# A change to a kernel

A Trainium2 kernel in raw Bass. Each change is traced through the code before it is run; then its result is given, and at the end why.

## The inputs

From the reference program:

~~~python
D_MODEL = 1024
BATCH = 1
SEQ = 256
DEPTH = 1
RET_HEADS = 4
RET_QK_DIM = 128
RET_V_DIM = 256
RET_CHUNK = 128
RET_QK_W = RET_HEADS * RET_QK_DIM
RET_V_W = RET_HEADS * RET_V_DIM
NA_HEADS = 8
NA_HEAD_DIM = 64
NA_W = NA_HEADS * NA_HEAD_DIM
GRID_W = 64
NA_WIN_ROWS = 8
NA_WIN_COLS = 16
NA_Q_BLOCK_COLS = 16
NA_K_BLOCK_COLS = 32
NA_REL_ROWS = 2 * NA_WIN_ROWS - 1
NA_REL_COLS = 2 * NA_WIN_COLS - 1
D_FF = 2816
RMS_EPS = 1e-6
ROPE_BASE = 10000.0
NEG_INF = -1e30
MIX_SPLITS = (RET_QK_W, RET_QK_W, RET_V_W, RET_V_W, NA_W, NA_W, NA_W, D_MODEL, D_MODEL)
MIX_IN_W = sum(MIX_SPLITS)
DEPTH_2 = 2
N_MIXERS = 2
N_MOBA_LAYERS = (DEPTH_2 + 1) // 2
N_DIFF_LAYERS = DEPTH_2 // 2
MOBA_HEAD_DIM = 64
MOBA_HEADS = D_MODEL // MOBA_HEAD_DIM
MOBA_BLOCK = 256
MOBA_TOPK = 3
MOBA_Q_CHUNK = 16
DIFF_HEAD_DIM = 64
DIFF_HEADS = D_MODEL // (2 * DIFF_HEAD_DIM)
DIFF_Q_BLOCK = 128
D_FF_2 = 4 * D_MODEL
ROPE_THETA = 500000.0
MOBA_ROT = MOBA_HEAD_DIM // 4
LN_EPS = 1e-5
def setup_inputs(seed=0):
    out = dict(first_inputs(seed))
    for name, value in second_inputs(seed + 1).items():
        if name != "x":
            out[name + "_2"] = value
    return out
def setup_inputs(seed=0):
    import zlib
    import numpy as np
    out = dict(_drawn_inputs(seed))
    spreads = {}
    factors = {'na_rel_bias': 8.0,
     'ffn2_post_norm': 3.357,
     'diff_lam_q1_2': 5.783,
     'diff_lam_k1_2': 4.168,
     'diff_lam_k2_2': 3.695,
     'diff_subln_g_2': 8.0}
    for name, (base, spread) in spreads.items():
        noise = np.random.default_rng([zlib.crc32(name.encode()), seed]).standard_normal(out[name].shape)
        drawn = base * np.exp(spread * noise) if base else spread * noise
        out[name] = __import__('jax').numpy.asarray(drawn.astype(out[name].dtype))
    for name, factor in factors.items():
        out[name] = (out[name] * factor).astype(out[name].dtype)
    return out
~~~

## The kernel

This version passes the check below. Parts that the changes do not touch are left out, as marked.

~~~python
from contextlib import ExitStack
import math
import numpy as np
import concourse.bass as bass
from concourse import mybir
ALU = mybir.AluOpType
ACT = mybir.ActivationFunctionType
AX = mybir.AxisListType
F32 = mybir.dt.float32
F32R = mybir.dt.float32r
U32 = mybir.dt.uint32
I32 = mybir.dt.int32
# ... lines 13 to 15 left out
D = 1024
# ... lines 17 to 32 left out
NA_H, NA_D = 8, 64
# ... lines 34 to 36 left out
REL_USED = 2 * GRID_R - 1
# ... lines 38 to 70 left out
LATE = (S_MLP1, S_MLP2)
# ... lines 72 to 80 left out
def chunk_bank(b, t, h, c):
    return 2 if b in LATE and (t, h) == (0, 0) and c >= 2 else quarter_bank(b, t, h)
# ... lines 83 to 115 left out
class Steps:
    def __init__(self, sem):
        self.sem, self.n = sem, 0
    def inc(self, ins):
        ins.then_inc(self.sem, 1)
        self.n += 1
    def wait(self, eng):
        eng.wait_ge(self.sem, self.n)
def two_blocks_kernel(nc, d, out):
    with ExitStack() as ctx:
        def sb(name, shape, dt=F32):
            return ctx.enter_context(nc.sbuf_tensor(name, shape, dt))
        def sem(name):
            return ctx.enter_context(nc.semaphore(name))
# ... lines 130 to 182 left out
        ps = ctx.enter_context(nc.psum_tensor("ps", [P, 8 * BANK], F32))
        def bank(b, n=1):
# ... lines 185 to 190 left out
        zt = part(2048, NT * D, NT)
# ... lines 192 to 219 left out
        rel = area[0:REL_USED * NA_H, 11264 - P:11264]
        mod_rows = piece_acc[0:96, 0, 0:P]
        row_a, row_g, row_b = (aux[:, i * D:(i + 1) * D] for i in range(3))
        ffn_hT = [(hT_hi, hT_lo, 0), (hT_hi, hT_lo, 2), (hT2_hi, hT2_lo, 0)]
        mlp_hT = [(hT_hi, hT_lo, 0), (hT2_hi, hT2_lo, 0)]
        turned_hT = [(hT_hi, hT_lo, 0), (hT_hi, hT_lo, 2), (hT2_hi, hT2_lo, 0), (hT2_hi, hT2_lo, 2)]
        turned_lo, turned_sum, turned_sq = part(0, 512, 2), part(512, 512, 2), part(1024, 512, 2)
        relu_t = [aux[:, 1024 + 512 * i:1536 + 512 * i] for i in range(2)]
        rot1 = aux[:, 2048:2304].rearrange("p (c t n) -> p c t n", c=2, t=NT)
        rope1_t = [aux[:, 2304 + 256 * i:2560 + 256 * i] for i in range(4)]
        row_ffn = part(12288, D)
        lam_in, lam_prod = part(4096, 4 * HD, 4), part(4096 + 4 * HD, HD)
        ada_mlp = part(4096, 2 * UNIT)
        squares_of = aux[:, 3584:4096].rearrange("p (t n) -> p t n", t=NT)
        quarter_f32 = [aux[:, 3072:3584], aux[:, 3584:4096]]
        sq_dump = part(0, 4 * BANK, 4)
        w_landed = [sem(f"w_landed{i}") for i in range(RING)]
        w_hi, w_lo, w_used = sem("w_hi"), sem("w_lo"), sem("w_used")
        act_done, hid_done = sem("act_done"), sem("hid_done")
        hidT, hidT_hi, hidT_lo = sem("hidT"), sem("hidT_hi"), sem("hidT_lo")
        up_low, up_sum, up_sq = sem("up_low"), sem("up_sum"), sem("up_squared")
        turned_hi_done, turned_lo_done = sem("turned_hi"), sem("turned_lo")
        part_done = sem("part_done")
        sq_done = sem("sq_done")
        shift_done = sem("shift_done")
        x_quarter, z_quarter = sem("x_quarter"), sem("z_quarter")
        xT_done, xT_out, xT_lo_done = sem("xT_done"), sem("xT_out"), sem("xT_lo_done")
# ... lines 247 to 252 stand in the diff
        ch_act, ch_lo = sem("ch_act"), sem("ch_lo")
        x_new = sem("x_new")
        xsq_done, rstd_x_done = sem("xsq_done"), sem("rstd_x_done")
        proj_out = sem("proj_out")
        rot_done, headT, headT_out = sem("rot_done"), sem("headT"), sem("headT_out")
        mod_landed = [sem("mod_landed0"), sem("mod_landed1")]
        mod_step = sem("mod_step")
        piece_done, mod_sums = sem("piece_done"), sem("mod_sums")
        vec_step, pool_step = sem("vec_step"), sem("pool_step")
        ld_ident, ld_x = sem("ld_ident"), [[sem(f"ld_x{t}{h}") for h in range(2)] for t in range(NT)]
        table_zero, still_zero = sem("table_zero"), sem("still_zero")
        first_landed, first_hi, first_lo = sem("first_landed"), sem("first_hi"), sem("first_lo")
        first_x, first_x_hi = sem("first_x"), sem("first_x_hi")
        ld_gain = sem("ld_gain")
        ld_vec, ld_vec2, ld_const, ld_row, ld_tab = sem("ld_vec"), sem("ld_vec2"), sem("ld_const"), sem("ld_row"), sem("ld_tab")
        vecT, vec_out, c_done = sem("vecT"), sem("vec_out"), sem("c_done")
        small_exp, small_in = sem("small_exp"), sem("small_in")
        exponent_done, decay_done = sem("exponent_done"), sem("decay_done")
        ret_s, ret_p, ret_y, ret_sq, ret_out = (sem("ret_" + n) for n in ("scores", "probs", "sums", "squares", "out"))
        gate_rg, gated, half_merged, merged = sem("gate_rg"), sem("gated"), sem("half_merged"), sem("merged")
        rel_zero, rel_in, rel_out, bias_in = (sem(n) for n in ("rel_zero", "rel_in", "rel_out", "bias_in"))
        at_norm = sem("at_norm")
# ... lines 275 to 285 left out
        def wait_part(eng, s, t, n):
            if (t, n) == (1, 1):
                eng.wait_ge(w_used, LAST_UNIT[s] + 1)
            elif (t, n) == (1, 0) and s in BY_UNIT:
                eng.wait_ge(w_used, LAST_UNIT[s])
            else:
                eng.wait_ge(part_done, PARTS_BEFORE[s] + 2 * t + n + 1)
        def out_part(s, t, n):
            return bank(OUT_BANK[s] + 2 * t + n)
        def tile(t):
            return slice(t * P, (t + 1) * P)
        def half_cols(h):
            return slice(h * BANK, (h + 1) * BANK)
# ... lines 299 to 301 left out
        def _(sp):
            def slot_free(u):
                if u >= RING:
                    sp.wait_ge(w_used, u + 1 - RING)
# ... lines 306 to 372 left out
            def first_half(w, half):
                dst = w_raw[:, 0, :].rearrange("p (k g f) -> p k g f", k=4, g=2)
                w = w.rearrange("(k p) (g f) -> p k g f", p=P, g=2)
                for g in range(2):
                    sp.dma_start(dst[:, 2 * half:2 * half + 2, g, :], w[:, 2 * half:2 * half + 2, g, 0:FF_B])\
                        .then_inc(w_landed[0] if half else first_landed, 16)
            def quarter_in(t, h):
                sp.dma_start(x[:, t, half_cols(h)], d["x"][0, tile(t), half_cols(h)]).then_inc(ld_x[t][h], 16)
# ... lines 381 to 407 left out
            for t in range(NT):
                for h in range(2):
# ... lines 410 to 415 left out
                    sp.dma_start(out[0, tile(t), half_cols(h)], x[:, t, half_cols(h)]).then_inc(stored, 16)
# ... lines 417 to 422 left out
        def _(pe):
# ... lines 424 to 429 left out
            def in_unit(u, lhs, c0, banks, first, last, ch=None, part=False, tiles=range(NT), middle=None):
# ... lines 431 to 433 left out
                for t in tiles:
# ... lines 435 to 442 left out
                    if t == NT - 1:
                        mm.then_inc(w_used, 1)
                    elif part:
                        mm.then_inc(part_done, 1)
            def down_part(u, h, c0, t, n, first, last):
                rhi = hi_w[:, ring_slot(u), :].rearrange("p (k n) -> p k n", k=2)
                rlo = lo_w[:, ring_slot(u), :].rearrange("p (k n) -> p k n", k=2)
                for k in range(2):
                    mm = three(bank(2 * t + n), h[0][:, h[2] + c0 + k, tile(t)], h[1][:, h[2] + c0 + k, tile(t)],
                               rhi[:, k, half_cols(n)], rlo[:, k, half_cols(n)], first and k == 0, last and k == 1)
                return mm
            def down_unit(u, h, c0, first):
# ... lines 455 to 458 left out
                mm.then_inc(w_used, 1)
            def down_tail(s, units, last_T, src, lo_done=hidT_lo):
# ... lines 461 to 470 left out
                for (u, h, c0, b), n in order:
# ... lines 472 to 474 left out
                    if u == units[-1][0]:
                        mm.then_inc(part_done, 1)
                for u, h, c0, b in units:
                    mm = down_part(u, h, c0, 1, 0, False, u == units[-1][0])
                mm.then_inc(part_done, 1)
                for i, (u, h, c0, b) in enumerate(units):
                    down_part(u, h, c0, 1, 1, False, u == units[-1][0]).then_inc(w_used, 1)
                    if src is x and i < 2:
                        x_quarter_T(s + 1, 0, i, src)
                    if src is zt and i >= 1:
                        x_quarter_T(s + 1, 0, i - 1, src)
            def x_quarter_T(b, t, h, src):
                if b == 0:
                    pe.wait_ge(ld_x[t][h], 16)
                elif b - 1 in RMS_STAGES:
                    pe.wait_ge(x_quarter, quarter(b - 1, t, h))
                else:
                    pe.wait_ge(z_quarter, quarter(b - 1 - S_MOBA, t, h))
                for c in range(4):
                    off = first_chunk(c) if (b, t, h) == (0, 0, 0) else quarter_bank(b, t, h) * BANK + c * P
                    mm = pe.transpose(ps[:, off:off + P], src[:, t, (4 * h + c) * P:(4 * h + c + 1) * P], ident[:, :])
                mm.then_inc(xT_done, 1)
            def entry_unit(u, b, t, block, half, between=None):
# ... lines 498 to 511 left out
                if t == NT - 1:
                    mm.then_inc(w_used, 1)
            def late_T(b, pair):
                if pair == 0:
                    pe.wait_ge(z_half, LATE.index(b) + 1)
                else:
                    pe.wait_ge(z_quarter, quarter(b - 1 - S_MOBA, 0, 0))
                for c in (2 * pair, 2 * pair + 1):
                    off = chunk_bank(b, 0, 0, c) * BANK + c * P
                    mm = pe.transpose(ps[:, off:off + P], zt[:, 0, c * P:(c + 1) * P], ident[:, :])
# ... lines 522 to 531 left out
            def first_unit():
# ... lines 533 to 535 left out
                x_quarter_T(0, 1, 0, x)
# ... lines 537 to 544 left out
                pe.wait_ge(w_hi, 1)
                by_high(0, 0, 3)
                x_quarter_T(0, 0, 1, x)
# ... lines 548 to 550 left out
                x_quarter_T(0, 1, 1, x)
# ... lines 552 to 560 left out
                mm.then_inc(w_used, 1)
            def second_unit():
                for t in range(NT):
                    pe.wait_ge(xT_lo_done, entry_quarter(0, t, 1))
                    for k in range(4):
                        if t == 0 and k < 2:
                            pe.wait_ge(first_hi, 4 + k)
                        if t == 0 and k == 2:
                            pe.wait_ge(w_hi, 2)
# ... lines 570 to 576 left out
                mm.then_inc(w_used, 1)
            def entry(u0, b, src):
                def second_tile_T():
                    x_quarter_T(b, 1, 0, src)
                    x_quarter_T(b, 1, 1, src)
                first_three = [(u0, 0, 0), (u0 + 1, 0, 1), (u0 + 2, 1, 0)]
                for u, block, half in first_three:
                    entry_unit(u, b, 0, block, half, second_tile_T if src is zt and block == 1 else None)
                    if src is x and half == 1:
                        second_tile_T()
                for u, block, half in first_three:
                    entry_unit(u, b, 1, block, half)
            def late_entry(u0, b):
                n = LATE.index(b)
                def weights(u):
                    return [w[:, ring_slot(u), :].rearrange("p (k n) -> p k n", k=4) for w in (hi_w, lo_w)]
                def x_high(u, block, half, t, ks, parts=(0, 1)):
                    for k in ks:
                        for part in parts:
                            mm = pe.matmul(bank(4 + 2 * block + t), xT_hi[:, 4 * half + k, tile(t)], weights(u)[part][:, k, :],
                                           start=half == 0 and k == 0 and part == 0, stop=False)
                    return mm
                def x_low(u, block, half, t, ks):
                    for k in ks:
                        mm = pe.matmul(bank(4 + 2 * block + t), xT_lo[:, 4 * half + k, tile(t)], weights(u)[0][:, k, :],
                                       start=False, stop=half == 1 and k == 3)
                    return mm
# ... lines 604 to 614 stand in the diff
                x_high(u0 + 2, 1, 0, 0, (2, 3), (0,))
                pe.wait_ge(xT_lo_done, quarter(b, 0, 0))
                x_low(u0, 0, 0, 0, (2, 3))
# ... lines 618 to 629 stand in the diff
                x_high(u0, 0, 0, 1, range(4))
                pe.wait_ge(xT_lo_done, quarter(b, 1, 0))
                x_low(u0, 0, 0, 1, range(4)).then_inc(w_used, 1)
                pe.wait_ge(xT_lo_done, quarter(b, 1, 1))
                x_high(u0 + 1, 0, 1, 1, range(4))
                x_low(u0 + 1, 0, 1, 1, range(4)).then_inc(w_used, 1)
                x_high(u0 + 2, 1, 0, 1, range(4))
                x_low(u0 + 2, 1, 0, 1, range(4)).then_inc(w_used, 1)
            def transposes(src, col0, n, off0):
                for c in range(n):
                    for t in range(NT):
                        off = off0 + c * SEQ + t * P
                        mm = pe.transpose(ps[:, off:off + P], src[:, t, col0 + c * P:col0 + (c + 1) * P], ident[:, :])
                return mm
            def chunks_of(src, col0, n, off0):
                for c in range(n):
                    transposes(src, col0 + c * P, 1, off0 + c * SEQ).then_inc(chunksT, 1)
            def hidden_T(b, i, chunks):
                pe.wait_ge(hid_done, b + 1)
                transposes(hid, 0, chunks, (4 + 2 * (i % 2)) * BANK).then_inc(hidT, 1)
            def pair_free(b):
                pe.wait_ge(hidT_hi, b - 1)
                pe.wait_ge(hidT_lo, b - 1)
# ... lines 653 to 691 left out
            def mlp(s, u0, b0, t0):
                def up_turned(j):
# ... lines 694 to 710 left out
                    mm.then_inc(w_used, 1)
# ... lines 712 to 718 left out
                    pe.wait_ge(hidT_lo, b0 + 1)
                    down_unit(u0 + 4 + half, mlp_hT[0], 2 * half, half == 0)
                hidden_T(b0 + 1, 1, 4)
                for j in range(2):
                    up_turned(j)
                    pe.wait_ge(hidT_lo, b0 + 2)
                    down_unit(u0 + 7 + 2 * j, mlp_hT[1], 2 * j, False)
                for j in range(2, N_TURN - 2):
                    up_turned(j)
                    down_turned(j - 2)
                up_turned(N_TURN - 2)
                up_turned(N_TURN - 1)
                down_turned(N_TURN - 4)
                down_tail(s, [(u0 + turned_down(j), turned_hT[j % 4], 0, t0 + j) for j in range(N_TURN - 3, N_TURN)],
                          lambda: None, None if s == S_MLP2 else zt, turned_lo_done)
            def proj(u0, pb, b, half, tiles=range(NT)):
                if b >= 2 and half == 0 and 0 in tiles:
                    pe.wait_ge(proj_out, pb + b - 1)
                pair = 4 + 2 * (b % 2)
                in_unit(u0 + 2 * b + half, xT, 4 * half, [pair, pair + 1], half == 0, half == 1, tiles=tiles)
            def idle_products(n):
                for _ in range(n):
# ... lines 741 to 752 stand in the diff
            second_unit()
            for t in range(NT):
                entry_unit(U_FFN1 + 2, 0, t, 1, 0)
            swiglu(S_FFN1, U_FFN1, B_FFN1, None)
            entry(U_MIX, S_MIX, x)
            def ret_scores(h):
                pe.wait_ge(headT_out, 3)
                if h >= 2:
                    pe.wait_ge(ret_p, h - 1)
                for m in range(NT):
                    off = (h % 2) * BANK + m * SEQ
                    mm = pe.matmul(ps[:, off:off + SEQ], kT[:, h, m * P:(m + 1) * P], qT[:, h, :],
                                   start=True, stop=True)
                mm.then_inc(ret_s, 1)
            def ret_outputs(h):
                pe.wait_ge(ret_p, h + 1)
                pe.wait_ge(proj_out, PB_MIX + 5 + h // 2)
                pe.wait_ge(headT_out, 4)
                if h >= 2:
                    pe.wait_ge(ret_out, h - 1)
                for t in range(NT):
                    for m in range(NT):
# ... lines 775 to 858 left out
            for t in range(NT):
                in_unit(u + 7, hT, 0, [5, 7], True, False, tiles=[t])
                in_unit(u + 8, xT, 4, [4, 6], False, True, CH_MERGED, part=True, tiles=[t])
                if t == 1:
                    for h in range(2):
                        x_quarter_T(S_FFN2, 0, h, x)
                in_unit(u + 9, xT, 4, [5, 7], False, True, CH_MERGED, part=True, tiles=[t])
            swiglu(S_FFN2, U_FFN2, B_FFN2, x, (0, PIECES_A))
            def attention(s, u0, pb, hb, ab, ch_o, diff):
# ... lines 868 to 913 left out
                                      moba_probsT[:, e * 3 * P:e * 3 * P + SEQ], start=True, stop=False)
                        for e in range(2):
                            mm = pe.matmul(ps[mine[e], off + P:off + SEQ], v2[:, 1, v_of[e]],
                                           moba_probsT[:, e * 3 * P + SEQ:(e + 1) * 3 * P], start=False, stop=True)
                        mm.then_inc(at_o, 1)
                        return
                    v_of = slice(c * P, c * P + P)
                    pe.matmul(ps[:, off:off + P], diff_probsT[:, 0:P], v2[:, 0, v_of], start=True, stop=True)
                    pe.matmul(ps[:, off + P:off + SEQ], diff_probsT[:, P:2 * P], v2[:, 0, v_of], start=True, stop=False)
                    pe.matmul(ps[:, off + P:off + SEQ], diff_probsT[:, 2 * P:3 * P], v2[:, 1, v_of],
                              start=False, stop=True).then_inc(at_o, 1)
                def outputs_T(pair):
                    pe.wait_ge(at_out, 2 * pair + 2)
                    pe.wait_ge(at_norm, NORMED[pair])
                    if pair < 2:
                        pe.wait_ge(proj_out, pb + 5)
                    else:
                        pe.wait_ge(at_m, ab + 8)
                    chunks_of(o2, 2 * pair * P, 2, PAIR_BANK[pair] * BANK)
                def modulation_rows():
                    pe.wait_ge(mod_fin, 1)
                    pe.transpose(ps[0:64, 3 * BANK:3 * BANK + P], mod_cols[:, 0:64], ident[:, :]).then_inc(mod_T, 1)
                def modulation_rows_2():
# ... lines 937 to 947 stand in the diff
                                   rhi[:, k, :], rlo[:, k, :], False, k == 3)
                    return mm
                entry(u0, s, zt if diff else x)
                do = {"H": heads_T, "S": scores, "W": weights_T, "O": outputs, "T": outputs_T}
                def middle(t):
                    for event in DIFF_MIDDLE[t]:
                        do[event[0]](int(event[1:]))
                for slot, between, events in DIFF_SLOTS if diff else MOBA_SLOTS:
                    if 3 <= slot < 14:
                        for t in range(NT):
                            if slot < 12:
                                proj(u0, pb, slot // 2, slot % 2, tiles=[t])
                            else:
                                n = slot - 12
                                if slot == 12 and t == 0 and diff:
                                    pe.wait_ge(ch_lo, ch_o + 4)
                                if slot == 12 and (t == 1 or not diff):
                                    pe.wait_ge(proj_out, pb + 5 + t)
                                in_unit(u0 + slot, xT if diff else hT, 0, [4 + n, 6 + n], True, False, ch_o, tiles=[t],
                                        middle=middle if diff and slot == 13 else None)
                            if t == 0:
                                for event in between:
                                    do[event[0]](int(event[1:]))
# ... lines 971 to 983 stand in the diff
                    if slot == 3:
                        if not diff:
                            modulation_rows()
                        else:
                            quadrant_sums(PIECES_A, N_PIECE - PIECES_A, 3)
                    if slot == 5 and diff:
                        modulation_rows_2()
            attention(S_MOBA, U_MOBA, PB_MOBA, 4, NA_H, CH_MOBA_O, False)
            mlp(S_MLP1, U_MLP1, B_MLP1, T_MLP1)
            attention(S_DIFF, U_DIFF, PB_DIFF, 8, NA_H + 8, CH_DIFF_O, True)
            mlp(S_MLP2, U_MLP2, B_MLP2, T_MLP2)
        @block.scalar
        def _(act):
            def split_hi(u):
                if u >= N_UNITS:
                    return
                act.wait_ge(w_landed[ring_slot(u)], landed(u))
                act.activation(hi_w[:, ring_slot(u), :], w_raw[:, ring_slot(u), :], ACT.Copy).then_inc(w_hi, 1)
            def split_hi_half(u, h):
                cols = slice(h * UNIT // 2, (h + 1) * UNIT // 2)
                act.wait_ge(w_landed[ring_slot(u)], landed(u))
                ins = act.activation(hi_w[:, ring_slot(u), cols], w_raw[:, ring_slot(u), cols], ACT.Copy)
                if h == 1:
                    ins.then_inc(w_hi, 1)
# ... lines 1008 to 1029 left out
            def late_pair(b, pair):
                scale, offset = aff_a[:, b - S_MOBA, :], aff_b[:, b - S_MOBA, :]
                if pair == 0:
                    act.wait_ge(xT_half, LATE.index(b) + 1)
# ... lines 1034 to 1047 left out
            def root_of(s, t):
                act.wait_ge(var_done, NT * ROOTED.index(s) + t + 1)
                act.activation(root[:, t:t + 1], moments[:, t, 1:2], ACT.Sqrt, bias=ln_eps[:, 0:1]).then_inc(root_done, 1)
            def normalise(s, t):
                act.wait_ge(shift_done, 2 * (s - S_MOBA) + t + 1)
                for h in range(2):
                    z = zt[:, t, half_cols(h)]
                    act.activation(z, z, ACT.Identity, scale=rstd[:, t:t + 1], bias=shift[:, t:t + 1])\
                       .then_inc(z_quarter, 1)
            def out_squares(s, t, n):
                wait_part(act, s, t, n)
                act.activation(sq_dump[:, 2 * t + n, :], out_part(s, t, n), ACT.Square, accum_out=sq[:, t, n:n + 1]).then_inc(sq_done, 1)
            def x_squares(s, t):
                if s >= 0:
                    act.wait_ge(x_quarter, quarter(s, t, 1))
                act.activation(zt[:, t, :], x[:, t, :], ACT.Square, accum_out=sq_x[:, t:t + 1]).then_inc(xsq_done, 1)
# ... lines 1064 to 1079 left out
            def after_ln(s, next_unit):
# ... lines 1081 to 1083 left out
                if b in LATE:
                    act.wait_ge(shift_done, 2 * (s - S_MOBA) + 1)
                    for i in range(2):
                        z = zt[:, 0, i * SEQ:(i + 1) * SEQ]
# ... lines 1088 to 1090 left out
                    z = zt[:, 0, half_cols(1)]
# ... lines 1092 to 1106 left out
            def swiglu(u0, b0, n, between=None):
                def activation(b, i):
                    act.wait_ge(w_used, u0 + 2 if i == 0 else u0 + 3 * i + 1 + (i == N_FF - 1) * -1)
# ... lines 1110 to 1147 left out
            def mlp(u0, b0, t0):
                def activation(b, i):
                    act.wait_ge(w_used, u0 + 2 if i == 0 else u0 + 4 * i)
# ... lines 1151 to 1161 left out
                def low_part(j):
                    act.wait_ge(w_used, u0 + turned_up(j) + 1)
# ... lines 1164 to 1203 left out
            act.wait_ge(first_landed, 32)
# ... lines 1205 to 1208 left out
            for k, done in ((2, first_hi), (3, w_hi)):
# ... lines 1210 to 1217 left out
            act.activation(hi_w[:, 1, UNIT // 2:UNIT], w_raw[:, 1, UNIT // 2:UNIT], ACT.Copy).then_inc(w_hi, 1)
# ... lines 1219 to 1227 left out
            def mix_out(b):
                name, j = MIX_BLOCKS[b]
                act.wait_ge(w_used, U_MIX + 2 * b + 2)
# ... lines 1231 to 1249 left out
            for slot in range(2 * N_MIX):
# ... lines 1251 to 1269 left out
                if slot in (5, 6, 10, 11):
                    h = (5, 6, 10, 11).index(slot)
# ... lines 1272 to 1300 left out
            def attention(u0, pb, hb, ab, ch_o, diff):
                def project_out(b):
                    name, j = QKV_BLOCKS[b]
                    n = 2 * j + (name == "k")
                    act.wait_ge(w_used, u0 + 2 * b + 2)
# ... lines 1306 to 1433 left out
            z = zt[:, 0, half_cols(1)]
# ... lines 1435 to 1437 left out
            act.activation(sq_dump[:, 0, :], zt[:, 1, half_cols(1)], ACT.Square, scale=1.0 / 32.0, bias=last[:, 1:2],
# ... lines 1439 to 1443 left out
        def _(vec):
            steps = Steps(vec_step)
            def then(ins):
                steps.inc(ins)
                steps.wait(vec)
            def split_lo(u):
                if u >= N_UNITS:
                    return
                vec.wait_ge(w_hi, u + 1)
                vec.tensor_tensor(lo_w[:, ring_slot(u), :], w_raw[:, ring_slot(u), :], hi_w[:, ring_slot(u), :].bitcast(F32),
                                  ALU.subtract).then_inc(w_lo, 1)
            def split_lo_half(u, h):
                cols = slice(h * UNIT // 2, (h + 1) * UNIT // 2)
                vec.wait_ge(w_hi, u + 1)
                ins = vec.tensor_tensor(lo_w[:, ring_slot(u), cols], w_raw[:, ring_slot(u), cols],
                                        hi_w[:, ring_slot(u), cols].bitcast(F32), ALU.subtract)
                if h == 0:
                    steps.inc(ins)
                else:
                    steps.wait(vec)
                    ins.then_inc(w_lo, 1)
            def chunk_los(first, n, off, hi, lo, dst0, scale=None):
                for k in range(n):
# ... lines 1467 to 1469 left out
                    if scale is None:
                        ins = vec.tensor_tensor(lo[:, dst0 + k, :], src, h, ALU.subtract)
                    else:
                        ins = vec.scalar_tensor_tensor(out=lo[:, dst0 + k, :], in0=src, scalar=scale[:, k:k + 1],
                                                       in1=h, op0=ALU.mult, op1=ALU.subtract)
                    ins.then_inc(ch_lo, 1)
            def late_split(b, t, h, pair=None):
# ... lines 1477 to 1479 left out
                if pair == 0:
                    vec.wait_ge(xT_hi_pair, LATE.index(b) + 1)
# ... lines 1482 to 1486 left out
                vec.wait_ge(xT_hi_done, 4 * LATE.index(b) + 2 * t + h + 1)
# ... lines 1488 to 1528 left out
            def rms_part(s, row, weight, t, n):
# ... lines 1530 to 1532 left out
                steps.inc(vec.scalar_tensor_tensor(out=zt[:, t, half_cols(n)], in0=out_part(s, t, n), scalar=weight,
                                                   in1=row[:, half_cols(n)], op0=ALU.mult, op1=ALU.mult))
            def rms_finish(s, t):
# ... lines 1536 to 1539 left out
                rsqrt_of(rstd[:, t:t + 1], v)
                for h in range(2):
                    xh = x[:, t, half_cols(h)]
                    vec.scalar_tensor_tensor(out=xh, in0=zt[:, t, half_cols(h)], scalar=rstd[:, t:t + 1], in1=xh,
                                             op0=ALU.mult, op1=ALU.add).then_inc(x_quarter, 1)
            def after_rms(s, next_unit, row, weight):
                b = s + 1
                rms_part(s, row, weight, 0, 0)
                rms_part(s, row, weight, 0, 1)
                rms_finish(s, 0)
                split_lo(next_unit + 2)
                quarter_split(b, 0, 0)
                rms_part(s, row, weight, 1, 0)
                quarter_split(b, 0, 1)
                rms_part(s, row, weight, 1, 1)
                rms_finish(s, 1)
                quarter_split(b, 1, 0)
                quarter_split(b, 1, 1)
                if b in RMS_STAGES:
                    x_factor(s + 2)
                split_lo(next_unit + 3)
            def ln_gated(s, t, h):
                wait_part(vec, s, t, h)
# ... lines 1563 to 1569 stand in the diff
                steps.inc(vec.scalar_tensor_tensor(out=z, in0=x[:, t, half_cols(h)], scalar=ALPHA, in1=z, op0=ALU.mult,
                                                   op1=ALU.add))
            def ln_stats(t, h):
                steps.wait(vec)
                steps.inc(vec.bn_stats(bst[:, t, h, :], zt[:, t, half_cols(h)]))
            def ln_moments(t, h):
                ln_summed(t, h)
                ln_stats(t, h)
            def ln_variance(s, t):
                steps.wait(vec)
                vec.bn_aggr(moments[:, t, :], bst[:, t, :, :].rearrange("p c n -> p (c n)")).then_inc(var_done, 1)
                vec.wait_ge(var_done, NT * ROOTED.index(s) + t + 1)
                steps.inc(vec.tensor_scalar(half_var[:, t:t + 1], moments[:, t, 1:2], -0.5, -0.5 * LN_EPS, ALU.mult, ALU.add))
            def ln_rstd(s, t):
                y, h = newton[:, 2, 3:4], newton[:, 3, 3:4]
                vec.wait_ge(root_done, NT * ROOTED.index(s) + t + 1)
                then(vec.reciprocal(y, root[:, t:t + 1]))
                then(vec.scalar_tensor_tensor(out=h, in0=y, scalar=y, in1=half_var[:, t:t + 1], op0=ALU.mult, op1=ALU.mult))
                then(vec.scalar_tensor_tensor(out=rstd[:, t:t + 1], in0=h, scalar=1.5, in1=y, op0=ALU.add, op1=ALU.mult))
            def ln_part(s, t, h):
                ln_gated(s, t, h)
                ln_moments(t, h)
            def ln_finish(t):
                v = newton[:, 0, 3:4]
                steps.wait(vec)
                then(vec.bn_aggr(moments[:, t, :], bst[:, t, :, :].rearrange("p c n -> p (c n)")))
                then(vec.tensor_scalar(v, moments[:, t, 1:2], 1.0 / K2, LN_EPS / K2, ALU.mult, ALU.add))
                rsqrt_of(rstd[:, t:t + 1], v)
            def ln_shift(t):
                vec.scalar_tensor_tensor(out=shift[:, t:t + 1], in0=moments[:, t, 0:1], scalar=-1.0,
                                         in1=rstd[:, t:t + 1], op0=ALU.mult, op1=ALU.mult).then_inc(shift_done, 1)
            def after_ln(s, next_unit):
                b = s + 1
                ln_part(s, 0, 0)
                ln_part(s, 0, 1)
                ln_variance(s, 0)
                ln_rstd(s, 0)
# ... lines 1607 to 1612 stand in the diff
                    ln_summed(1, 1)
                    late_split(b, 0, 0, 1)
                    ln_stats(1, 1)
                    ln_variance(s, 1)
                    late_split(b, 0, 1)
                    ln_rstd(s, 1)
                    ln_shift(1)
                    split_lo(next_unit + 2)
                    late_split(b, 1, 0)
                    late_split(b, 1, 1)
                else:
                    split_lo(next_unit + 2)
                    ln_part(s, 1, 0)
                    quarter_split(b, 0, 0)
                    ln_gated(s, 1, 1)
                    quarter_split(b, 0, 1)
                    ln_moments(1, 1)
                    ln_variance(s, 1)
                    ln_rstd(s, 1)
                    ln_shift(1)
                    quarter_split(b, 1, 0)
                    quarter_split(b, 1, 1)
                split_lo(next_unit + 3)
            def x_update(s, t):
                vec.wait_ge(z_quarter, quarter(s - S_MOBA, t, 1))
                then(vec.tensor_tensor(x[:, t, :], zt[:, t, :], row_g, ALU.mult))
                vec.tensor_tensor(x[:, t, :], x[:, t, :], row_b, ALU.add).then_inc(x_new, 1)
            def finish():
                def centred(t, h):
                    z = zt[:, t, half_cols(h)]
                    steps.inc(vec.scalar_tensor_tensor(out=z, in0=z, scalar=moments[:, t, 0:1], in1=row_g[:, half_cols(h)],
                                                       op0=ALU.subtract, op1=ALU.mult))
                def shifted(t, h):
                    steps.wait(vec)
                    vec.scalar_tensor_tensor(out=x[:, t, half_cols(h)], in0=zt[:, t, half_cols(h)], scalar=rstd[:, t:t + 1],
                                             in1=row_b[:, half_cols(h)], op0=ALU.mult, op1=ALU.add).then_inc(x_fin, 1)
# ... lines 1649 to 1658 left out
                steps.wait(vec)
                then(vec.bn_aggr(moments[:, 1, :], bst[:, 1, 0, :]))
                vec.tensor_scalar(centre, moments[:, 1, 0:1], -1.0 / 32.0, None, ALU.mult).then_inc(last_centre, 1)
                steps.inc(vec.tensor_scalar(half_mean, moments[:, 1, 0:1], 0.5, None, ALU.mult))
                steps.inc(vec.tensor_scalar(half_var_0, moments[:, 1, 1:2], 0.5, LN_EPS, ALU.mult, ALU.add))
                ln_gated(S_MLP2, 1, 1)
                z = zt[:, 1, half_cols(1)]
                steps.wait(vec)
                vec.scalar_tensor_tensor(out=z, in0=x[:, 1, half_cols(1)], scalar=ALPHA, in1=z, op0=ALU.mult, op1=ALU.add,
                                         accum_out=total_1).then_inc(last_sum, 1)
                vec.wait_ge(last_sum, 1)
                steps.inc(vec.tensor_scalar(distance, total_1, 1.0 / D, half_mean, ALU.mult, ALU.subtract))
                steps.inc(vec.tensor_scalar(moments[:, 1, 0:1], total_1, 1.0 / D, half_mean, ALU.mult, ALU.add))
                steps.wait(vec)
# ... lines 1673 to 1685 left out
                steps.wait(vec)
                for i in range(2):
                    cols = last_cols(i)
                    vec.scalar_tensor_tensor(out=x[:, 1, cols], in0=zt[:, 1, cols], scalar=rstd[:, 1:2], in1=row_b[:, cols],
# ... lines 1690 to 1696 left out
            def piece_half(p, half, buf):
                vec.wait_ge(mod_landed[half], 16 * p + 16)
                acc = piece_acc[:, 0, :]
                for k in range(4):
# ... lines 1701 to 1706 left out
                    else:
                        vec.wait_ge(mod_step, KD * p + c)
                        ins = vec.scalar_tensor_tensor(out=acc, in0=row, scalar=c_act[:, c:c + 1], in1=acc,
# ... lines 1710 to 1716 left out
            def mod_columns(n, b, c0, cols):
                vec.wait_ge(mod_sums, n)
                for g in range(4):
                    rows = slice(32 * g, 32 * g + 32)
                    src = ps[rows, b * BANK:b * BANK + 4 * cols].rearrange("p (c g) -> p c g", g=4)[:, :, g]
                    ins = vec.tensor_tensor(mod_cols[rows, c0:c0 + cols], src, adab_cols[rows, c0:c0 + cols], ALU.add)
                then(ins)
            def swiglu(u0, b0, first, p0, n_pieces, between=None, sums=None):
                def product(b, i):
# ... lines 1726 to 1728 left out
                    for t in range(NT):
                        off = (4 + 2 * (i % 2) + t) * BANK + FF_B
                        ins = vec.scalar_tensor_tensor(out=hid[:, t, 0:FF_B], in0=ps[:, off:off + FF_B],
# ... lines 1732 to 1892 left out
            for c in range(2):
                steps.inc(vec.tensor_scalar(hi[:, c, :], first[c], f1[:, c:c + 1], None, ALU.mult))
            steps.wait(vec)
# ... lines 1896 to 1905 left out
            for c in (0, 1):
                steps.inc(vec.tensor_scalar(hi[:, c, :], second[c], f1[:, c:c + 1], None, ALU.mult))
            steps.wait(vec)
            low_part(lo[:, 0, :], second[0], 0, hi[:, 0, :])
            low_part(lo[:, 1, :], second[1], 1, hi[:, 1, :]).then_inc(first_x, 1)
            for c in (2, 3):
                steps.inc(vec.tensor_scalar(hi[:, c, :], second[c], f1[:, c:c + 1], None, ALU.mult))
            steps.wait(vec)
            low_part(lo[:, 2, :], second[2], 2, hi[:, 2, :]).then_inc(xT_out, 1)
            low_part(lo[:, 3, :], second[3], 3, hi[:, 3, :]).then_inc(xT_lo_done, 1)
            vec.wait_ge(w_hi, 1)
# ... lines 1917 to 1921 left out
            vec.wait_ge(w_hi, 2)
# ... lines 1923 to 1933 left out
            for slot in range(2 * N_MIX):
# ... lines 1935 to 1960 left out
                if slot in (2, 4):
# ... lines 1962 to 1965 left out
                    for t in range(NT):
# ... lines 1967 to 1975 left out
                        ins = vec.tensor_tensor(b, tm[2], tm[3], ALU.add)
# ... lines 1977 to 1992 left out
                if slot in (5, 6, 10, 11):
                    h = (5, 6, 10, 11).index(slot)
# ... lines 1995 to 2026 left out
            for n in range(2):
                vec.wait_ge(w_used, u + n + 1)
# ... lines 2029 to 2033 left out
            def merge(n):
                vec.wait_ge(w_used, u + 4 + 2 * n)
# ... lines 2036 to 2047 left out
            after_rms(S_MIX, U_FFN2, row_a, 1.0)
            swiglu(U_FFN2, B_FFN2, 0, PIECES[0], PIECES[1], sums=first_modulation)
            after_rms(S_FFN2, U_MOBA, row_ffn, 0.5)
            def attention(u0, pb, hb, ab, ch_o, diff):
# ... lines 2052 to 2086 left out
                def combine(c):
# ... lines 2088 to 2095 left out
                    for t, cols in enumerate([slice(0, P), slice(P, 3 * P)]):
                        ins = vec.scalar_tensor_tensor(out=probs_w[:, cols], in0=probs[c % 2][:, 3 * P:6 * P][:, cols],
# ... lines 2098 to 2100 left out
                def shares(c):
# ... lines 2102 to 2106 left out
                    for t, cols in enumerate([slice(0, P), slice(P, 3 * P)]):
                        n = (t + 1) * P
                        ins = vec.tensor_tensor(both[:, :, cols], both[:, :, cols],
# ... lines 2110 to 2159 left out
                for slot, between, events in ATTENTION:
# ... lines 2161 to 2171 left out
                    if slot in (2, 4, 8):
                        rotate((2, 4, 8).index(slot))
# ... lines 2174 to 2223 left out
                    scores(5)
                    split_lo(u0 + 15)
                    scores(6)
                    shares(5)
                    outputs(4)
                    shares(6)
                    scores(7)
                    shares(7)
                    outputs(5)
                    split_lo(u0 + 16)
                    outputs(6)
                    split_lo(u0 + 17)
                    outputs(7)
            attention(U_MOBA, PB_MOBA, 4, NA_H, CH_MOBA_O, False)
            after_ln(S_MOBA, U_MLP1)
            mlp(U_MLP1, B_MLP1, T_MLP1, S_MOBA, PIECES[0] + PIECES[1])
            after_ln(S_MLP1, U_DIFF)
            attention(U_DIFF, PB_DIFF, 8, NA_H + 8, CH_DIFF_O, True)
            after_ln(S_DIFF, U_MLP2)
            mlp(U_MLP2, B_MLP2, T_MLP2, S_DIFF)
            finish()
        @block.gpsimd
# ... lines 2246 to 2254 stand in the diff
                pool.dma_start(dst, src.to_broadcast([P, D])).then_inc(ld_row, 16)
            ada = [d["ada_w_2"][layer].rearrange("(k p) n -> p k n", p=P) for layer in range(2)]
            def modulation(p0, n, buf):
                for p in range(p0, p0 + n):
                    layer, i = p // (N_PIECE // 2), p % (N_PIECE // 2)
                    for half in range(2):
                        if p >= 1:
                            pool.wait_ge(mod_step, KD * (p - 1) + 4 * half + 4)
                        dst = buf[:, half * UNIT:(half + 1) * UNIT].rearrange("p (k n) -> p k n", k=4)
                        pool.dma_start(dst, ada[layer][:, 4 * half:4 * half + 4, i * BANK:(i + 1) * BANK])\
                            .then_inc(mod_landed[half], 16)
            pool.wait_ge(w_lo, AHEAD)
            const(decay[:, 0:RET_H], d["ret_decay_fwd"].to_broadcast([P, RET_H]))
            const(decay[:, RET_H:2 * RET_H], d["ret_decay_bwd"].to_broadcast([P, RET_H]))
            for i, name in enumerate(("diff_lam_q1_2", "diff_lam_k1_2", "diff_lam_q2_2", "diff_lam_k2_2")):
                const(lam_in[:, i, :], d[name].to_broadcast([P, HD]))
            const(subln[:, :], d["diff_subln_g_2"].to_broadcast([P, P]))
            const(na_mask[:, :], d["na_mask"])
            const(quad[:, :], d["quad"])
            vector(later_rows[0:32, :], d["ln_g_2"].rearrange("l j (k p) -> (l j k) p", p=P))
            vector(later_rows[32:64, :], d["ln_b_2"].rearrange("l j (k p) -> (l j k) p", p=P))
            vector(adab_rows[:, :], d["ada_b_2"].rearrange("l (k p) -> (l k) p", p=P))
# ... lines 2277 to 2280 left out
            pool.wait_ge(rel_zero, 1)
            pad = GRID - 1 - REL_C // 2
            for h in range(NA_H):
                pool.dma_start(rel[h * REL_USED:(h + 1) * REL_USED, pad:pad + REL_C],
                               d["na_rel_bias"][0, h, 8 - GRID_R:7 + GRID_R, :]).then_inc(rel_in, 16)
            pool.wait_ge(rel_in, 16 * NA_H)
            pool.dma_start(rel_dram.rearrange("r (q c) -> r q c", c=P),
                           rel.unsqueeze(1).broadcast_to([REL_USED * NA_H, GRID, P])).then_inc(rel_out, 16)
# ... lines 2289 to 2300 left out
            row(row_a, d["mix_post_norm"])
# ... lines 2302 to 2316 left out
            for n, s in enumerate((S_MOBA, S_MLP1, S_DIFF, S_MLP2)):
                layer, j = n // 2, n % 2
                r0 = 48 * layer + 24 * j + 16
                row(row_a, mod_dram[r0:r0 + KD, :].rearrange("k p -> (k p)").unsqueeze(0))
# ... lines 2321 to 2332 left out
            z = zt[:, 0, half_cols(1)]
            pool.wait_ge(ld_row, 16 * 3 * (S_MLP2 - S_MOBA + 2))
            pool.wait_ge(side_normed, 1)
            pool.tensor_tensor(z, z, row_g[:, half_cols(1)], ALU.mult).then_inc(side_gated, 1)
            pool.wait_ge(side_gated, 1)
            pool.tensor_tensor(x[:, 0, half_cols(1)], z, row_b[:, half_cols(1)], ALU.add).then_inc(side_fin, 1)
# ... lines 2339 to 2372 left out
~~~

## The check

Each version is built for the chip and then run in the instruction-level simulator with its race detector on. The run must end, and the outputs must be finite and agree with the reference within bounds. A version can fail by a data race, a semaphore race, a deadlock, NaN or inf, wrong values, a read of memory that it has not written, or a refusal by the build. The simulator fills memory that was never written with NaN and refuses most reads of bytes that still belong to an earlier tile. The race detector takes semaphore waits and drains, with what follows from them, as order. Queue order serves between TensorE's matmuls and transposes, except in the row-tile case below; on another engine it does not order a compute instruction's write after an earlier compute instruction's read, whatever the distance. It also counts as data races, when nothing orders them, two engines on one PSUM bank and 32-partition quadrant, reads included; two matmuls from different row tiles of one tiling mode into one bank and quadrant; and two Pool instructions in which different Q7 cores both read or both write the same 16 partitions, the cores being counted from each operand's start partition. A wait on an engine's compute instruction covers its earlier compute instructions. Most reads of SBUF or PSUM bytes last written under another tensor's name are refused, padding included.

## Change 1, to the kernel above

~~~diff
--- before.py
+++ after.py
@@ -247,6 +247,7 @@
         var_done, root_done = sem("var_done"), sem("root_done")
         xT_pair, xT_lo_pair = sem("xT_pair"), sem("xT_lo_pair")
         z_half, xT_half = sem("z_half"), sem("xT_half")
+        third_part_taken = sem("third_part_taken")
         xT_hi_pair, xT_hi_done = sem("xT_hi_pair"), sem("xT_hi_done")
         norm_in, norm_root = sem("norm_in"), sem("norm_root")
         chunksT = sem("chunksT")
@@ -604,11 +605,12 @@
                 low_ready(u0)
                 pe.wait_ge(xT_hi_pair, n + 1)
                 x_high(u0, 0, 0, 0, (0, 1))
+                pe.wait_ge(w_hi, u0 + 3)
+                pe.wait_ge(third_part_taken, n + 1)
+                x_high(u0 + 2, 1, 0, 0, (0, 1), (0,))
                 pe.wait_ge(xT_lo_pair, pair_no(b, 0))
                 x_low(u0, 0, 0, 0, (0, 1))
                 x_quarter_T(b, 0, 1, zt)
-                pe.wait_ge(w_hi, u0 + 3)
-                x_high(u0 + 2, 1, 0, 0, (0, 1), (0,))
                 x_low(u0 + 2, 1, 0, 0, (0, 1))
                 pe.wait_ge(xT_hi_done, 4 * n + 1)
                 x_high(u0, 0, 0, 0, (2, 3))
@@ -618,12 +620,13 @@
                 x_low(u0 + 2, 1, 0, 0, (2, 3))
                 low_ready(u0 + 1)
                 pe.wait_ge(xT_hi_done, 4 * n + 2)
-                x_high(u0 + 1, 0, 1, 0, range(4))
+                x_high(u0 + 1, 0, 1, 0, (0, 1, 2))
+                x_quarter_T(b, 1, 0, zt)
+                x_high(u0 + 1, 0, 1, 0, (3,))
                 pe.wait_ge(xT_lo_done, quarter(b, 0, 1))
                 x_low(u0 + 1, 0, 1, 0, (0, 1))
-                x_quarter_T(b, 1, 0, zt)
+                x_quarter_T(b, 1, 1, zt)
                 x_low(u0 + 1, 0, 1, 0, (2, 3))
-                x_quarter_T(b, 1, 1, zt)
                 low_ready(u0 + 2)
                 x_high(u0 + 2, 1, 0, 0, range(4), (1,))
                 pe.wait_ge(xT_hi_done, 4 * n + 3)
@@ -741,12 +744,12 @@
                     pe.matmul(ps[:, 3 * BANK:3 * BANK + SEQ], piece_acc[:, 0, 0:P], piece_acc[:, 0, SEQ:2 * SEQ],
                               start=True, stop=True)
             pe.wait_ge(still_zero, 1)
-            idle_products(2)
+            idle_products(3)
             pe.wait_ge(ld_ident, 16)
+            x_quarter_T(0, 0, 0, x)
             pe.wait_ge(ld_gain, 16)
             pe.transpose(ps[:, 2 * BANK:2 * BANK + KD], vec_rows[0:KD, :], ident[0:KD, 0:KD]).then_inc(vecT, 1)
-            x_quarter_T(0, 0, 0, x)
-            idle_products(1)
+            idle_products(3)
             first_unit()
             pe.wait_ge(ld_vec, VEC_LOADS)
             pe.transpose(ps[:, 3 * BANK:3 * BANK + 32], vec_rows[0:32, :], ident[0:32, 0:32]).then_inc(vecT, 1)
@@ -937,11 +940,11 @@
                     pe.wait_ge(mod_fin, 2)
                     pe.transpose(ps[0:32, 3 * BANK + SEQ:3 * BANK + SEQ + P], mod_cols[:, 64:96], ident[:, :])\
                         .then_inc(mod_T, 1)
-                def last_quarter(n, t, c):
+                def last_chunks(n, t, ks):
                     u = u0 + 14 + n
                     rhi = hi_w[:, ring_slot(u), :].rearrange("p (k n) -> p k n", k=4)
                     rlo = lo_w[:, ring_slot(u), :].rearrange("p (k n) -> p k n", k=4)
-                    for k in range(c, c + 2):
+                    for k in ks:
                         if t == 0:
                             pe.wait_ge(ch_lo, ch_o + 4 + k + 1)
                         mm = three(bank(4 + n + 2 * t), xT_hi[:, 4 + k, tile(t)], xT_lo[:, 4 + k, tile(t)],
@@ -971,13 +974,11 @@
                     elif slot == 14:
                         for n in range(2):
                             low_ready(u0 + 14 + n)
-                            last_quarter(n, 0, 0)
-                            last_quarter(n, 0, 2).then_inc(part_done, 1)
-                        last_quarter(0, 1, 0)
-                        last_quarter(0, 1, 2).then_inc(w_used, 1)
-                        last_quarter(1, 1, 0)
+                            last_chunks(n, 0, range(4)).then_inc(part_done, 1)
+                        last_chunks(0, 1, range(4)).then_inc(w_used, 1)
+                        last_chunks(1, 1, (0, 1, 2))
                         late_T(s + 1, 0)
-                        last_quarter(1, 1, 2).then_inc(w_used, 1)
+                        last_chunks(1, 1, (3,)).then_inc(w_used, 1)
                         late_T(s + 1, 1)
                     for event in events:
                         do[event[0]](int(event[1:]))
@@ -1563,7 +1564,11 @@
                 if (t, h) == (0, 0):
                     vec.wait_ge(ld_row, 16 * 3 * (s - S_MOBA + 2))
                 z = zt[:, t, half_cols(h)]
-                steps.inc(vec.tensor_tensor(z, out_part(s, t, h), row_a[:, half_cols(h)], ALU.mult))
+                ins = vec.tensor_tensor(z, out_part(s, t, h), row_a[:, half_cols(h)], ALU.mult)
+                if s + 1 in LATE and (t, h) == (1, 0):
+                    ins.then_inc(third_part_taken, 1)
+                else:
+                    steps.inc(ins)
             def ln_summed(t, h):
                 z = zt[:, t, half_cols(h)]
                 steps.wait(vec)
@@ -1607,6 +1612,7 @@
                 ln_shift(0)
                 if b in LATE:
                     ln_gated(s, 1, 0)
+                    vec.wait_ge(third_part_taken, LATE.index(b) + 1)
                     ln_moments(1, 0)
                     ln_gated(s, 1, 1)
                     late_split(b, 0, 0, 0)
@@ -2246,9 +2252,10 @@
         def _(pool):
             def vector(dst, src):
                 pool.dma_start(dst, src).then_inc(ld_vec2, 16)
+            pool.memset(rel[:, :], 0.0).then_inc(rel_zero, 1)
+            pool.wait_ge(first_landed, 32)
             for col, name in ((C_MIX, "mix_pre_norm"), (C_F2, "ffn2_pre_norm"), (C_C, "c_2")):
                 pool.dma_start(vec_rows[col:col + KD, :], d[name].rearrange("o (k p) -> (o k) p", p=P)).then_inc(ld_vec, 16)
-            pool.memset(rel[:, :], 0.0).then_inc(rel_zero, 1)
             def const(dst, src):
                 pool.dma_start(dst, src).then_inc(ld_const, 16)
             def row(dst, src):
~~~

### Trace

1. The diff, hunk by hunk.
 - Semaphores: a new `third_part_taken`.
 - `late_entry`, first hunk: the waits `w_hi >= u0 + 3` and `third_part_taken >= n + 1`, with `x_high(u0 + 2, 1, 0, 0, (0, 1), (0,))`, move ahead of the `xT_lo_pair` wait and of `x_quarter_T(b, 0, 1, zt)`. The bank is 4 + 2*1 + 0 = 6.
 - `late_entry`, second hunk: `x_quarter_T(b, 1, 0, zt)` moves up between chunks 2 and 3 of `x_high(u0 + 1, ...)`, ahead of the wait on `xT_lo_done`. `x_quarter_T(b, 1, 1, zt)` moves ahead of the second `x_low`.
 - Start of the TensorE program: 2 and 1 idle products become 3 and 3 (bank 3). The first x transposes go before the gain transpose into bank 2.
 - `last_quarter` becomes `last_chunks(n, t, ks)`, and slot 14 is split 3 + 1 around `late_T(s + 1, 0)`.
 - `ln_gated`: at (1, 0) of a stage before a LATE one, the increment goes to the new semaphore. `after_ln` waits on it.
 - Pool: the `rel` memset goes first, then `wait_ge(first_landed, 32)`, then the `vec_rows` loads.

2. Bank 6 in `late_entry`. The LATE stages follow the two attention stages, whose output accumulates in `bank(4 + n + 2 * t)`, so part (t=1, n=0) is bank 6. Could the first matmul of unit u0+2, which has `start` true (half 0, k 0, part 0), overwrite that part while VectorE reads it? The reader is `ln_gated(s, 1, 0)`, whose instruction now ends in `then_inc(third_part_taken, 1)`, and the matmul sits behind `pe.wait_ge(third_part_taken, n + 1)`. For MLP1, n = 0 and one increment comes from S_MOBA. For MLP2, n = 1 and the second comes from S_DIFF. `after_ln(S_MLP1, ...)` has s+1 = S_DIFF, and `ln_gated(S_MLP2, ...)` has s+1 beyond LATE, so neither adds one. The increment is on the reading instruction itself, so the wait means that the read has completed. The other reader of part (1, 0) would be an RMS square, which does not belong to these stages. Closed.

3. Accumulation in bank 6. The start matmul clears the bits, and chunks 0 and 1 (high part) follow. Then come `x_low` (0, 1), `x_high` (2, 3), `x_low` (2, 3), and `x_high(range(4), (1,))`; unit 0's half-1 work stays in bank 4. No second start falls in bank 6, because `part == 0` with `k == 0` occurs once for this tile. The set of products is the same, and the sum differs at most in order. The operands are ready: `xT_hi` chunks 0 and 1 by `pe.wait_ge(xT_hi_pair, n + 1)`, and the hi weights by `w_hi >= u0 + 3`.

4. Can the earlier waits deadlock? For `third_part_taken`, VectorE reaches `ln_gated(s, 1, 0)` after `ln_shift(0)`, and needs `w_used` from `last_chunks(0, 1, range(4))`, which TensorE issued in slot 14, before `late_entry`. VectorE waits for no late transpose before it; `late_split(b, 0, 0, 0)` stands after it. Closed.
 For `w_hi >= u0 + 3`, ScalarE must split unit u0+2 without needing `x_quarter_T(b, 0, 1)`, which now stands behind the wait. Its place in ScalarE's program is left out. The old TensorE order put the wait directly after that transpose and before `xT_hi_done >= 4n + 1`, which belongs to quarter (0, 0); that fits a split done before quarter (0, 1), but does not prove it. A residual doubt stays. The weight's slot is no issue: units u0 to u0+2 are held together, so the ring has at least three slots.

5. The replaced step count in VectorE. `ln_summed(1, 0)` reads and rewrites `z` right after `ln_gated(1, 0)`, and its `steps.wait` no longer counts that write. Is the read after write left open? `vec.wait_ge(third_part_taken, LATE.index(b) + 1)` stands between them, and the increment is on the writer. The VectorE page of the Trainium skill says that AWS's compiler treats a same-engine read after write as needing a semaphore; here it has one. Every later `steps.wait` compares with `self.n`, which does not count this instruction, so counter and semaphore stay equal. In the non-LATE path `steps.inc(ins)` runs as before.

6. `x_quarter_T(b, 1, 0, zt)` ahead of `xT_lo_done >= quarter(b, 0, 1)`. If its bank were that of quarter (0, 1), could it overwrite chunks still being read? `quarter_bank` is left out, but the transpose itself waits for `z_quarter` of (t=1, h=0). That comes from `normalise(s, 1)`, which waits for the second `shift_done`, from `ln_shift(1)`. In `after_ln`, `late_split(b, 0, 1)` stands before `ln_rstd(s, 1)` and `ln_shift(1)`, so VectorE's reads of quarter (0, 1) are covered. That split itself waits for `xT_out`, so ScalarE's reads of it are covered as well. Quarter (0, 0), its bank-2 chunks included, was consumed before that. Closed whatever the bank.
 Deadlock: `z_quarter` (1, 0) needs work only up to quarter (0, 1), already transposed, and `xT_hi_done >= 4n + 2` has been waited for. The matmuls jumped over, `x_high` k = 3 and the first `x_low`, increment nothing. Closed.

7. `x_quarter_T(b, 1, 1, zt)` ahead of `x_low` (2, 3). No wait separates its old and new places, and its own `z_quarter` wait follows directly from the h loop of `normalise`. The `xT_done` order stays (1, 0) then (1, 1). Transposes between matmuls write other banks than 4, which holds the open sum: banks 4 to 7 hold sums, and the same transposes stood inside the same open group in the old order.

8. `last_chunks`. `range(4)` runs k = 0, 1, 2, 3, with `ch_lo >= ch_o + 5 .. ch_o + 8` at t = 0, then `part_done`. For (1, 1), (0, 1, 2) runs, then `late_T(s + 1, 0)`, then (3,), whose return value takes `w_used`. `k == 3` still closes the group, and the function returns the last `mm`. Does `late_T` pair 0 wait for something produced by chunk 3? It waits on `z_half`, from ScalarE after the first `shift_done`, which needs parts (0, 0) and (0, 1) only; both have their `part_done`. Closed.

9. Start of the program. Now x transposes come first, then the bank-2 transpose of `vec_rows[0:KD]`. `first_chunk` is left out; could it lie in bank 2, or in bank 3 beside the idle products? Previously the x transposes followed the bank-2 transpose with no wait on its reader, so sharing bank 2 would have been an unordered write against a read; likewise `idle_products(1)` followed the x transposes directly, against readers of bank 3. Both are excluded by the passing order. `ld_ident` is waited before either transpose, and `ld_gain` before the gain one. The idle products read the zeroed `piece_acc` after `still_zero`, and the last of them still stands before `first_unit`, so the orders that later writers of `piece_acc` rely on include them. `vecT` and `xT_done` keep their counts.

10. Pool. `first_half` with half 0 issues g = 0 and g = 1, 16 each on `first_landed`: 32, the value ScalarE awaits too. These are SP loads into the first ring slot, with no dependence on Pool's vector loads visible. The `vec_rows` loads come later, yet their TensorE reader waits on `ld_vec >= VEC_LOADS` after `first_unit`. The memset writes `rel` before everything else on Pool, and `rel_zero` is incremented by it as before; the relative-bias loads wait for `rel_zero`. Nothing needs `ld_vec` before `first_landed`, as far as printed lines show. Operands stay legal: the memset is in SBUF.

11. Weighing. The riskiest new access is the early start matmul into bank 6, closed by `pe.wait_ge(third_part_taken, n + 1)` against the increment on the read of part (1, 0). The next, the early second-tile transpose, is closed by the chain through `ln_shift(1)`. What remains is the unseen place of ScalarE's split of unit u0+2, where a cycle is possible but not suggested by the old order. The forecast is a pass.

Verdict before the run: it passes the check (chance of passing: 86 in 100).

### Result

The version passed the check. It also gave the right result on a Trainium2 chip.

## Why change 1 passed

A near version failed with a data race:

~~~text
PsumBankConflict: PSUM bank conflict (core 0): PE WRITE(ps) and the earlier DVE READ(ps) both use PSUM bank 6, partitions 0-31, and nothing orders them: the earlier instruction is DVE instruction #844 and engine PE is only synchronized with DVE instructions through #843.
Prior Instruction I-9886 : DVE TensorTensor wait:S[w_used]>=117 out=[dt.float32@area_set+3072:[[13824, 128], [1, 512]]] in=[dt.float32@ps_set+3072:[[4096, 128], [1, 512]], dt.float32@aux_set:[[4096, 128], [1, 512]]] op=AluOpType.mult  update:S[vec_step]++1
[cut]
~~~

From that version to this one:

~~~diff
--- before.py
+++ after.py
@@ -248,4 +248,5 @@
         xT_pair, xT_lo_pair = sem("xT_pair"), sem("xT_lo_pair")
         z_half, xT_half = sem("z_half"), sem("xT_half")
+        third_part_taken = sem("third_part_taken")
         xT_hi_pair, xT_hi_done = sem("xT_hi_pair"), sem("xT_hi_done")
         norm_in, norm_root = sem("norm_in"), sem("norm_root")
@@ -606,4 +607,5 @@
                 x_high(u0, 0, 0, 0, (0, 1))
                 pe.wait_ge(w_hi, u0 + 3)
+                pe.wait_ge(third_part_taken, n + 1)
                 x_high(u0 + 2, 1, 0, 0, (0, 1), (0,))
                 pe.wait_ge(xT_lo_pair, pair_no(b, 0))
@@ -1563,5 +1565,9 @@
                     vec.wait_ge(ld_row, 16 * 3 * (s - S_MOBA + 2))
                 z = zt[:, t, half_cols(h)]
-                steps.inc(vec.tensor_tensor(z, out_part(s, t, h), row_a[:, half_cols(h)], ALU.mult))
+                ins = vec.tensor_tensor(z, out_part(s, t, h), row_a[:, half_cols(h)], ALU.mult)
+                if s + 1 in LATE and (t, h) == (1, 0):
+                    ins.then_inc(third_part_taken, 1)
+                else:
+                    steps.inc(ins)
             def ln_summed(t, h):
                 z = zt[:, t, half_cols(h)]
@@ -1607,4 +1613,5 @@
                 if b in LATE:
                     ln_gated(s, 1, 0)
+                    vec.wait_ge(third_part_taken, LATE.index(b) + 1)
                     ln_moments(1, 0)
                     ln_gated(s, 1, 1)
~~~

The place most easily broken is bank 6. In `late_entry` the line `x_high(u0 + 2, 1, 0, 0, (0, 1), (0,))` opens a sum in bank 4 + 2·1 + 0 = 6, where part (1, 0) of the attention output also stands (`bank(4 + n + 2 * t)`), read by `ln_gated(s, 1, 0)`.

In the passing kernel before the change, that matmul stood after `pe.wait_ge(xT_lo_pair, pair_no(b, 0))`. VectorE signals this pair in `late_split(b, 0, 0, 0)` (likely; the increment is left out), after `ln_gated(s, 1, 0)`, so the wait covered the read. The change puts the matmul ahead of that wait. `xT_hi_pair` reaches back, through ScalarE, only to `ln_shift(0)`, which precedes the read.

The near version, lacking `third_part_taken`, shows this. DVE #844 reads `ps_set+3072`, which is 6 × 512, with `op=AluOpType.mult`, while PE is synchronized only through #843, likely `ln_shift(0)`. `pe.wait_ge(third_part_taken, n + 1)`, incremented by the read itself, restores the order. Since that instruction left `steps`, `vec.wait_ge(third_part_taken, LATE.index(b) + 1)` orders VectorE's own later use of `z`.

The rule is in the check and the message: two engines on one PSUM bank and quadrant need an order. The Trainium skill's PSUM page reports the same hazard measured on trn2.

The trace in hindsight. Step 2 decided it, with step 5 closing the read after write that the replaced step count would have left open. One reason in step 7 is false: in the old order `x_quarter_T(b, 1, 1, zt)` stood after `x_low(u0 + 1, 0, 1, 0, (2, 3))`, whose k = 3 matmul closes the group in bank 4, so of the two second-tile transposes only the (1, 0) one stood inside that open group before. The change newly places the (1, 1) transpose there, and its safety rests on its bank not being 4. Step 3 also writes unit 0 where block 0 is meant, since the half-1 work in bank 4 is unit u0+1's. The counts hold: bank 6, one increment from S_MOBA and one from S_DIFF, 32 on `first_landed`.

Step 4 left open where ScalarE splits unit u0+2; the pass settles that no cycle arises. Steps 7 and 9 rest partly on the left-out `quarter_bank` and `first_chunk`, step 10 on unseen users of `ld_vec`, and step 2 on unprinted callers of `out_squares`. The pass shows no fault there in the simulator. Step 2 did not name `xT_lo_pair` as the order that the moved matmul lost.

To carry over. When a matmul that opens a PSUM bank is moved ahead of a semaphore wait, check whether that wait also covered another engine's last read of the bank; if the replacement semaphore takes over an instruction's increment, check the same-engine readers that relied on the old count.
